# A change to a kernel

A Trainium2 kernel in raw Bass. Each change is traced through the code before it is run; then its result is given, and at the end why.

## The inputs

From the reference program:

~~~python
D_MODEL = 1024
BATCH = 1
SEQ = 4096
DEPTH = 1
CHUNK = 64
PLE_DIM = 256
GLA_HEADS = 4
GLA_DK = 64
GLA_DV = 128
GLA_WIDTH = GLA_HEADS * GLA_DV
GLA_QK = GLA_HEADS * GLA_DK
GATE_RANK = 16
GATE_TAU = 16.0
CONV_WIDTH = 512
CONV_K = 3
D_MIX = GLA_WIDTH + CONV_WIDTH
SPLITS = [GLA_QK, GLA_QK, GLA_WIDTH, GLA_WIDTH, GATE_RANK,
          CONV_WIDTH, CONV_WIDTH, CONV_WIDTH, CONV_WIDTH]
D_IN = int(sum(SPLITS))
EPS = 1e-6
kernel_name = "hybrid_gla_shortconv_block"
_drawn_inputs = setup_inputs
def setup_inputs(seed: int = 0) -> dict:
    key = jax.random.key(seed)
    ks = jax.random.split(key, 16)
    f32 = jnp.float32
    x = jax.random.normal(ks[0], (BATCH, SEQ, D_MODEL), f32)
    p = jax.random.normal(ks[1], (DEPTH, BATCH, SEQ, PLE_DIM), f32)
    norm_w = 1.0 + 0.02 * jax.random.normal(ks[2], (DEPTH, D_MODEL), f32)
    w_in = jax.random.normal(ks[3], (DEPTH, D_MODEL, D_IN), f32) * D_MODEL ** -0.5
    w_alpha_up = jax.random.normal(ks[4], (DEPTH, GATE_RANK, GLA_QK), f32) * GATE_RANK ** -0.5
    b_alpha = 0.5 + 0.1 * jax.random.normal(ks[5], (DEPTH, GLA_QK), f32)
    gla_norm_w = 1.0 + 0.02 * jax.random.normal(ks[6], (DEPTH, GLA_DV), f32)
    conv_w = jax.random.normal(ks[7], (DEPTH, CONV_K, CONV_WIDTH), f32) * CONV_K ** -0.5
    conv_b = 0.02 * jax.random.normal(ks[8], (DEPTH, CONV_WIDTH), f32)
    w_out = jax.random.normal(ks[9], (DEPTH, D_MIX, D_MODEL), f32) * D_MIX ** -0.5
    w_ple = jax.random.normal(ks[10], (DEPTH, PLE_DIM, D_MODEL), f32) * PLE_DIM ** -0.5
    w_ple_gate = jax.random.normal(ks[11], (DEPTH, D_MODEL, D_MODEL), f32) * D_MODEL ** -0.5
    b_ple_gate = 0.02 * jax.random.normal(ks[12], (DEPTH, D_MODEL), f32)
    final_norm_w = 1.0 + 0.02 * jax.random.normal(ks[13], (D_MODEL,), f32)
    return {"x": x, "p": p, "norm_w": norm_w, "w_in": w_in, "w_alpha_up": w_alpha_up,
            "b_alpha": b_alpha, "gla_norm_w": gla_norm_w, "conv_w": conv_w, "conv_b": conv_b,
            "w_out": w_out, "w_ple": w_ple, "w_ple_gate": w_ple_gate, "b_ple_gate": b_ple_gate,
            "final_norm_w": final_norm_w}
def setup_inputs(seed=0):
    import zlib
    import numpy as np
    out = dict(_drawn_inputs(seed))
    spreads = {}
    factors = {'norm_w': 2.899,
     'b_alpha': 3.218,
     'gla_norm_w': 178.832,
     'conv_b': 67.267,
     'b_ple_gate': 200.0,
     'final_norm_w': 20.592,
     'w_ple_gate': 30.256,
     'p': 7.363,
     'w_ple': 7.373}
    for name, (base, spread) in spreads.items():
        noise = np.random.default_rng([zlib.crc32(name.encode()), seed]).standard_normal(out[name].shape)
        drawn = base * np.exp(spread * noise) if base else spread * noise
        out[name] = __import__('jax').numpy.asarray(drawn.astype(out[name].dtype))
    for name, factor in factors.items():
        out[name] = (out[name] * factor).astype(out[name].dtype)
    return out
~~~

## The kernel

This version passes the check below. Parts that the changes do not touch are left out, as marked.

~~~python
from contextlib import ExitStack
import concourse.bass as bass
from concourse import mybir
P = 128
D_MODEL, SEQ = 1024, 4096
TB = 512
NB = SEQ // TB
KT = D_MODEL // P
HEADS, DK, DV = 4, 64, 128
QK, RANK, CHUNK = HEADS * DK, 16, 64
KA = QK + RANK
TT = TB // P
NCH = TB // CHUNK
# ... lines 14 to 23 stand in the diff
F32R = mybir.dt.float32r
ACT = mybir.ActivationFunctionType
ALU = mybir.AluOpType
GLA = 0
SUM_ROWS = P // TT
LOG_EXP = "natural_log_exp_and_others"
V_NORM, V_GLA, V_CW, V_CB, V_BG, V_FIN = 0, 8, 9, 21, 25, 33
N_VEC = 41
W_KA, W_V, W_Q, W_G, N_W = 0, 4, 8, 10, 14
# ... lines 33 to 35 left out
NP = NB // 2
# ... lines 37 to 40 left out
A_BANK = (2, 0, 1, 5)
C_BANK = (6, 3, 4, 7)
# ... lines 43 to 46 left out
RESULT = ((0, 0), (1, 1), (1, 0), (0, 1))
# ... lines 48 to 52 left out
C_RING = (6, 3)
PLE_RING = (4, 7)
# ... lines 55 to 61 stand in the diff
PREP_STORES = (1, 1, 2, 2, 1, 7)
PLAIN = ((P1, 0, 0), (P2, 0, 1), (P4, 1, 1))
# ... lines 64 to 69 left out
def build(nc, xb, pb, w_ka, w_in, w_out, w_gate, w_ple, w_up, b_alpha, vectors, masks,
          out, y_scratch, h_scratch, n_scratch, w_scratch, g_scratch):
    with ExitStack() as ctx:
        def sb(name, shape, dt=F32):
            return ctx.enter_context(nc.sbuf_tensor(name, shape, dt))
        def sem(name):
            return ctx.enter_context(nc.semaphore(name))
        def over(name, shape, at, dt=F32):
            return nc.alloc_sbuf_tensor_at(name, shape, dt, offset=at)
        ps = [ctx.enter_context(nc.psum_tensor(f"bank{i}", [P, 512], F32)) for i in range(8)]
# ... lines 80 to 82 left out
        XH = sb("XH", [P, KT, TB], F32R)
        xl_at = (nc.sbuf_base + 31) // 32 * 32
        XL = sb("XL", [P, KT, TB], F32R)
        at = (nc.sbuf_base + 31) // 32 * 32
        sb("region", [P, 78080 // 4])
        vec = sb("vec", [P, N_VEC])
        eps = sb("eps", [P, 1])
        mask_at = (nc.sbuf_base + 31) // 32 * 32
        mask = sb("mask", [P, P + 2])
        ones = sb("ones", [P, P], F32R)
        gamma = sb("gamma", [P, 2, NCH])
# ... lines 94 to 99 stand in the diff
        KAH = over("KAH", [P, KT, KA], w_at + 8 * BIG, F32R)
        KAL = over("KAL", [P, KT, KA], w_at + 8 * BIG + KT * KA * 4, F32R)
        qg_at = w_at + 8 * BIG + 2 * KT * KA * 4
        QG = over("QG", [P, 6, 2, KT, P], qg_at, F32R)
        L = over("L", [P, TT, QK], qg_at + 12 * BIG)
        v_sb = over("v_sb", [P, TT, HEADS * DV], qg_at + 13 * BIG)
        bias = over("bias", [P, QK], qg_at + 15 * BIG)
        wup = over("wup", [UP, QK], qg_at + 15 * BIG + QK * 4, F32R)
        ident = over("ident", [P, P], qg_at + 15 * BIG + 2 * QK * 4)
        RQ = over("RQ", [P, 4, 4, TB], at)
        raw = over("raw", [P, KT, TB], at)
        prep_at = at + 8 * ROW
        stage = over("stage", [P, 2, D_MODEL], prep_at)
# ... lines 113 to 121 left out
        ka_sb = over("ka_sb", [P, TT, KA], ka_at)
        sq_at = ka_at + TT * KA * 4
        sq = over("sq", [P, 2, TB], sq_at)
        L_hi = over("L_hi", [P, 2, 2 * QK], sq_at, F32R)
        r_at = sq_at + 2 * ROW
        R = over("R", [P, TB], r_at)
# ... lines 128 to 131 left out
        q_diag = [q_diag0, over("q_diag1", [P, NCH, 2, CHUNK], qd_at + 6 * ROW)]
        sg_at = qd_at + 8 * ROW
        sg = over("sg", [P, HEADS, TB], sg_at)
# ... lines 135 to 137 left out
        rt = over("rt", [P, TB], sg_at + 5 * ROW)
# ... lines 139 to 142 left out
        EA = over("EA", [P, 4, TB], at + 16 * ROW)
# ... lines 144 to 154 left out
        PL = over("PL", [P, 2, PLE_K, TB], w_at + 40 * ROW, F32R)
        PH = over("PH", [P, 2, PLE_K, TB], w_at + 44 * ROW, F32R)
        WPH = over("WPH", [P, PLE_K, KT, P], w_at + 48 * ROW, F32R)
# ... lines 158 to 165 left out
        first_squares = over("first_squares", [P, KT, TB], qg_at)
        early_ka = [L[:].rearrange("p t c -> p (t c)"), tmp[:].rearrange("p i c -> p (i c)")]
        early_v3 = over("early_v3", [P, 3, D_MODEL], sg_at)
        early_v = [early_v3[:, 0], early_v3[:, 1], early_v3[:, 2], y_sb[:].rearrange("p i c -> p (i c)")]
        consts_loaded = sem("consts_loaded")
# ... lines 171 to 177 stand in the diff
        v_lo = sem("v_lo")
# ... lines 179 to 187 stand in the diff
        x_free = sem("x_free")
        tile_done = [sem("tile_done_gla")]
        x_sq = sem("x_sq")
# ... lines 191 to 193 left out
        x_mean = sem("x_mean")
        x_root = sem("x_root")
        x_rstd = sem("x_rstd")
        n_stored = sem("n_stored")
        evacuated = sem("evacuated")
# ... lines 199 to 268 left out
        def wait_tile(eng, phase, b, i):
            if i == TILES[phase] - 1:
                eng.wait_ge(x_free, 8 * (8 * phase + b + 1))
            else:
                eng.wait_ge(tile_done[phase], (TILES[phase] - 1) * b + i + 1)
        def ka_place(b, t):
            return t if is_first(b) else t + 1
        def v_place(b, t):
            return 4 + t if is_first(b) or t > 0 else 0
# ... lines 278 to 292 left out
        def is_first(b):
            return isinstance(b, int) and b == 0
# ... lines 295 to 355 left out
                    eng.wait_ge(prep_stored[i], 16 * 4 * (3 * PREP_STORES[i] + LATE_STORES[i]))
# ... lines 357 to 364 stand in the diff
                sp.dma_start(n_scratch[b], raw[:]).then_inc(n_stored, 16)
            def store_heads(b):
                for h in range(HEADS):
                    sp.wait_ge(head_step, 2 * (4 * b + h) + H_DONE)
                    tokens = slice(h % 2 * TB // 2, (h % 2 + 1) * TB // 2)
                    sp.dma_start(y_scratch[b, :, h // 2 * 2:h // 2 * 2 + 2, tokens],
                                 y_sb[:, h % 2].rearrange("p (h t) -> p h t", h=2)).then_inc(y_stored[h % 2], 16)
# ... lines 372 to 379 stand in the diff
                    store_n(b + 1)
# ... lines 381 to 383 left out
            def first_weights():
                wait_prepared(sp, 1)
                wait_tile(sp, GLA, NB - 1, 7)
# ... lines 387 to 509 left out
            def gate(p):
# ... lines 511 to 531 left out
                stream_weights(p, 7 + P1)
# ... lines 533 to 558 stand in the diff
            store_heads(NB - 1)
# ... lines 560 to 577 left out
        def _(pool):
            pool.memset(ones[:].bitcast(F32), 1.0).then_inc(memsets, 1)
            pool.memset(eps[:], EPS).then_inc(memsets, 1)
            pool.memset(hist[:, NCH - 1], 0.0).then_inc(memsets, 1)
            for pair in range(2):
# ... lines 583 to 603 stand in the diff
                if n == W_V:
                    pool.wait_ge(ka_lo, 2)
# ... lines 606 to 618 stand in the diff
            def combine(n, ph, made, to, a, b, op):
# ... lines 620 to 622 left out
            def split(n, ph, q, made, i, j, hi_before):
                buf, hi = buffers_of(ph)
# ... lines 625 to 850 left out
        def _(pe):
            def big_tile(phase, b, i, acc_ap, products, after=None, waits=None):
                step = 8 * phase + b
                last = i == TILES[phase] - 1
                for k in range(KT):
# ... lines 856 to 860 left out
                    mm = nc.tensor.matmul(acc_ap, hl[0], hl[1], start=False, stop=(k == KT - 1))
                    if last:
                        mm.then_inc(x_free, 1)
                    elif k == KT - 1:
                        mm.then_inc(tile_done[phase], 1)
                    if after is not None:
                        after(k)
# ... lines 868 to 878 stand in the diff
                    nc.tensor.matmul(ka_bank, XH[:, k, tok], KAH[:, k], start=(k == 0), stop=False)
                    nc.tensor.matmul(ka_bank, XH[:, k, tok], KAL[:, k], start=False, stop=False)
# ... lines 881 to 887 stand in the diff
                mm.then_inc(tile_done[GLA], 1)
            def halfway(small):
                return lambda k: small() if k == 3 else None
# ... lines 891 to 895 left out
            def mean_of_split(bank, hi, lo):
                nc.tensor.matmul(ps[bank][:], ones[:], hi, start=True, stop=False)
                return nc.tensor.matmul(ps[bank][:], ones[:], lo, start=False, stop=True)
# ... lines 899 to 919 stand in the diff
                return ps[MAIN[i % 3]]
            def ka_tile(b, t, after=None):
                tok = slice(t * P, t * P + P)
# ... lines 923 to 967 stand in the diff
                big_tile(GLA, b, v_place(b, t), bank,
                         lambda k: ((XH[:, k, tok], VH[:, :, k]), (XH[:, k, tok], VL[:, :, k]),
                                    (XL[:, k, tok], VH[:, :, k])), after)
            def gla_tile(b, i, n, after=None, waits=None):
                weights(b, n)
                big_tile(GLA, b, i, main_bank(b, i)[:], stationary_w(QG[:, n - W_Q]), after, waits)
            def pair_out(b, pair, c):
                half = c // (NCH // 2)
# ... lines 976 to 987 left out
            def head_stat(b, h):
# ... lines 989 to 997 left out
                mean_of_split(SMALL, sum_hi[:], hsq_lo[:]).then_inc(head_mean, 1)
# ... lines 999 to 1005 stand in the diff
                    mm = nc.tensor.transpose(ps[SMALL][0:UP, t * P:t * P + P], a_rep[:, t], ident[:])
                mm.then_inc(aT_done, 1)
            def logits(b, i):
                for t in range(2 * i, 2 * i + 2):
                    mm = nc.tensor.matmul(ps[SMALL][:, (t % 2) * QK:(t % 2) * QK + QK],
                                          aT[:, t * P:t * P + P], wup[:], start=True, stop=True)
                mm.then_inc(z_done, 1)
# ... lines 1013 to 1048 left out
            def gla(b):
                tail = not is_first(b)
                def second_logits():
                    pe.wait_ge(z_ready, 2 * b + 1)
                    logits(b, 1)
# ... lines 1054 to 1065 left out
                if tail:
# ... lines 1067 to 1078 left out
                    logits(b, 0)
                    v_tile(b, 2, halfway(second_logits))
# ... lines 1081 to 1097 stand in the diff
                if is_last(b):
                    free_small()
                else:
                    pe.wait_ge(x_root, b + 2)
# ... lines 1102 to 1286 left out
            def turn_over(count):
                bank = ps[DS_BANK[0]][:].rearrange("p (i c) -> p i c", i=TT)
# ... lines 1289 to 1299 stand in the diff
                step(g)
# ... lines 1301 to 1303 left out
        def _(act):
            def split_hi(step, src):
                for k in range(KT):
                    act.wait_ge(n_ready, 8 * step + k + 1)
# ... lines 1308 to 1310 left out
            def x_squares(s, ks):
                for k in ks:
                    if k % 2 == 0:
                        act.wait_ge(raw_loaded[k // 2], 16 * (s + 1))
                    act.wait_ge(x_sum, 7 * (s - 1) + (max(1, k - 2) if k >= 2 else 0))
                    if k == 0 and not (isinstance(s, int) and s < 2):
                        act.wait_ge(cum_done, 2 * (s - 1))
                    nc.scalar.activation(sq[:, k % 2], raw[:, k], ACT.Square).then_inc(x_sq, 1)
            def x_sum_out(s):
                act.wait_ge(x_sum, 7 * s)
                nc.scalar.activation(sum_hi[:], R[:], ACT.Copy).then_inc(x_sum_hi, 1)
            def x_rms(s):
                act.wait_ge(x_mean, s + 1)
                nc.scalar.activation(R[:], ps[SMALL][:], ACT.Ln, bias=eps[:], scale=1.0 / D_MODEL).then_inc(
# ... lines 1325 to 1342 stand in the diff
            def ka_out(b, t):
                if not is_first(b):
# ... lines 1345 to 1359 stand in the diff
                wait_tile(act, GLA, b, 8 + t)
                for odd in range(2):
                    rows = slice(DK * odd, DK * odd + DK)
                    mm = nc.scalar.activation(
                        q_diag[t][rows, :, odd], ps[MAIN[(8 + t) % 3]][rows, :].rearrange("p (c t) -> p c t", c=NCH),
                        ACT.Copy, scale=DK ** -0.5)
                mm.then_inc(evacuated, 1)
# ... lines 1367 to 1373 stand in the diff
                    act.wait_ge(head_mean, 4 * b + h)
                nc.scalar.activation(hsq[:], ps[O_BANK[h % 2]][:], ACT.Square)
                nc.scalar.activation(sum_hi[:], ps[O_BANK[h % 2]][:], ACT.Square).then_inc(head_sq, 1)
            def head_rms(b, h):
# ... lines 1378 to 1383 stand in the diff
                nc.scalar.activation(rt[:], rt[:], ACT.Exp, scale=-0.5).then_inc(head_rstd, 1)
            def a_out(b):
# ... lines 1386 to 1388 left out
                nc.scalar.activation(aT[:], ps[SMALL][0:UP, :], ACT.Copy).then_inc(aT_hi, 1)
# ... lines 1390 to 1407 left out
            def gla(b):
                tail = not is_first(b)
                nxt = not is_last(b)
                if tail:
# ... lines 1412 to 1429 left out
                    if nxt:
                        x_squares(b + 1, (6, 7))
# ... lines 1432 to 1444 stand in the diff
                if tail:
                    head_rms(b - 1, 3)
# ... lines 1447 to 1457 stand in the diff
                g_out(b, 0)
# ... lines 1459 to 1607 left out
            def gate(p):
# ... lines 1609 to 1670 left out
                nc.scalar.preload_act_table_set(LOG_EXP)
# ... lines 1672 to 1710 stand in the diff
            act.wait_ge(up_loaded, 48)
            nc.scalar.activation(wup[:], wup_raw[:], ACT.Copy).then_inc(up_hi, 1)
# ... lines 1713 to 1718 left out
        def _(dve):
# ... lines 1720 to 1798 left out
            def state(b, ch):
                dve.wait_ge(ds_done, NCH * b + GROUP * (ch // GROUP + 1))
                if ch == 0:
                    dve.wait_ge(gamma_ready, 2 * b + 2)
                    if not is_first(b):
                        dve.wait_ge(o_done, HEADS * b)
                if not (is_first(b) and ch == 0):
                    dve.wait_ge(s_updated, 2 * (NCH * b + ch))
                for f in range(2):
                    nc.vector.scalar_tensor_tensor(out=hist[:, ch, f], in0=hist[:, (ch - 1) % NCH, f],
# ... lines 1809 to 1814 stand in the diff
                if tail:
# ... lines 1816 to 1838 left out
                split_decay(b, 0)
# ... lines 1840 to 1849 stand in the diff
                if nxt:
# ... lines 1851 to 1862 stand in the diff
                if s == 7 * ALL_STEPS:
                    return
                for h in range(2):
                    dve.wait_ge(sx_hi, 2 * s + h + 1)
                    k = slice(slot(s) + 2 * h, slot(s) + 2 * h + 2)
                    nc.vector.tensor_tensor(XL[:, k], RQ[:, OPERAND[s % 7], 2 * h:2 * h + 2], XH[:, k].bitcast(F32),
                                            ALU.subtract).then_inc(sx_lo, 1)
# ... lines 1870 to 2081 left out
            def gate(p):
# ... lines 2083 to 2130 left out
                gate_mix(p, 14)
                final_norm(p, 1, (2,))
# ... lines 2133 to 2176 stand in the diff
            over_blocks(dve, gla, apart=2)
            block_lo(0)
# ... lines 2179 to 2206 left out
    masks = np.concatenate([(same & (r[:, None] > r[None, :])) / tau,
                            ((r[:, None] // CHUNK) == np.arange(2)[None, :]) / tau, np.eye(P)],
                           axis=1).astype(np.float32)
# ... lines 2210 to 2216 left out
        "w_in": tiles(np.concatenate([v, q, g, conv], axis=1)), "w_out": tiles(np.asarray(w_out)[0]),
# ... lines 2218 to 2226 left out
    args.append(nc.dram_tensor("n_scratch", (NB, P, KT, TB), F32).ap())
# ... lines 2228 to 2233 left out
~~~

## The check

Each version is built for the chip and then run in the instruction-level simulator with its race detector on. The run must end, and the outputs must be finite and agree with the reference within bounds. A version can fail by a data race, a semaphore race, a deadlock, NaN or inf, wrong values, a read of memory that it has not written, or a refusal by the build. The simulator fills memory that was never written with NaN and refuses most reads of bytes that still belong to an earlier tile. The race detector takes semaphore waits and drains, with what follows from them, as order. Queue order serves between TensorE's matmuls and transposes, except in the row-tile case below; on another engine it does not order a compute instruction's write after an earlier compute instruction's read, whatever the distance. It also counts as data races, when nothing orders them, two engines on one PSUM bank and 32-partition quadrant, reads included; two matmuls from different row tiles of one tiling mode into one bank and quadrant; and two Pool instructions in which different Q7 cores both read or both write the same 16 partitions, the cores being counted from each operand's start partition. A wait on an engine's compute instruction covers its earlier compute instructions. Most reads of SBUF or PSUM bytes last written under another tensor's name are refused, padding included.

## Change 1, to the kernel above

~~~diff
--- before.py
+++ after.py
@@ -14,10 +14,8 @@
 PLE_K = 2
 UP = 96
 EPS = 1e-6
-FIRST_AHEAD = 2
-AHEAD_OF_MEAN, AHEAD_OF_KEYS = 10, 8
+AHEAD_OF_KEYS = 10
 V_BY_DVE = 4
-HALF_A, HALF_B = slice(0, TB // 2), slice(TB // 2, TB)
 BIG = D_MODEL * 4
 ROW = TB * 4
 F32 = mybir.dt.float32
@@ -55,7 +53,8 @@
 MAIN = (0, 1, 2)
 O_BANK = (3, 4)
 DS_BANK = (5, 6)
-FIRST_ROOT = (3, 4)
+FIRST_KEYS = (6, 3, 5, 0)
+V_BY_ACT = 2
 SMALL = 7
 H_SCALED, H_DONE = 1, 2
 TILES = {GLA: 14}
@@ -94,6 +93,7 @@
         suffix = over("suffix", [P, P], mask_at, F32R)
         member = mask[:, P:P + 2]
         member_of = sb("member_of", [P, SUM_ROWS])
+        tok_rstd = sb("tok_rstd", [P, TT])
         WC = over("WC", [P, 7, 4, 2, 4, P], w_at, F32R)
         VH = over("VH", [P, 4, KT, P], w_at, F32R)
         VL = over("VL", [P, 4, KT, P], w_at + 4 * BIG, F32R)
@@ -171,7 +171,8 @@
         vec_loaded = sem("vec_loaded")
         memsets = sem("memsets")
         stage_loaded = [sem(f"stage_loaded{i}") for i in range(2)]
-        early_loaded = [sem(f"early_loaded{i}") for i in range(6)]
+        early_loaded = [sem(f"early_loaded{i}") for i in range(4)]
+        key_loaded = [sem(f"key_loaded{i}") for i in range(4)]
         w_hi = sem("w_hi")
         ka_hi = sem("ka_hi")
         v_hi = sem("v_hi")
@@ -179,9 +180,9 @@
         w_ready = sem("w_ready")
         ka_lo = sem("ka_lo")
         raw_loaded = [sem(f"raw_loaded{i}") for i in range(4)]
-        first_loaded = [sem(f"first_loaded{i}") for i in range(4)]
-        first_sq, first_mean, first_root = (sem(f"first_{i}") for i in ("sq", "mean", "root"))
-        first_rstd, first_n, first_hi, first_lo = (sem(f"first_{i}") for i in ("rstd", "n", "hi", "lo"))
+        first_row, ident_loaded, first_half_stored = (sem(i) for i in ("first_row", "ident_loaded", "first_half_stored"))
+        first_sq, first_sum, first_scaled = (sem(f"first_{i}") for i in ("sq", "sum", "scaled"))
+        tok_done, tok_ready, v_hi_late = (sem(i) for i in ("tok_done", "tok_ready", "v_hi_late"))
         n_ready = sem("n_ready")
         x_hi = sem("x_hi")
         x_lo = sem("x_lo")
@@ -357,8 +358,8 @@
         block = ctx.enter_context(nc.Block())
         @block.sync
         def _(sp):
-            def load_raw(dst, src, step):
-                for c in range(4):
+            def load_raw(dst, src, pairs):
+                for c in pairs:
                     sp.dma_start(dst[:, 2 * c:2 * c + 2], src[:, 2 * c:2 * c + 2]).then_inc(raw_loaded[c], 16)
             def store_n(b):
                 sp.wait_ge(n_ready, 8 * (b + 1))
@@ -372,8 +373,14 @@
             def gla(b):
                 if not is_last(b):
                     sp.wait_ge(x_lo, 8 * (b + 1))
-                    sp.wait_ge(n_stored, 16 * (b + 1))
-                    load_raw(raw, xb[b + 1], b + 1)
+                    if is_first(b):
+                        sp.wait_ge(first_half_stored, 16)
+                        load_raw(raw, xb[1], range(2))
+                        sp.wait_ge(n_stored, 16)
+                        load_raw(raw, xb[1], range(2, 4))
+                    else:
+                        sp.wait_ge(n_stored, 16 * (b + 1))
+                        load_raw(raw, xb[b + 1], range(4))
                 if not is_first(b):
                     store_heads(b - 1)
                 if not is_last(b):
@@ -533,26 +540,22 @@
                 load_p(p + 1, 1)
                 stream_weights(p, 7 + P6)
                 stream_weights(p, 7 + P7)
-            for c in range(4):
-                sp.dma_start(raw[:, 2 * c:2 * c + 2, HALF_A], xb[0, :, 2 * c:2 * c + 2, HALF_A]).then_inc(
-                    first_loaded[c], 16)
+            sp.dma_start(raw[:, 0], xb[0, :, 0]).then_inc(first_row, 16)
             sp.dma_start(vec[:], vectors).then_inc(vec_loaded, 16)
-            for i in range(2):
-                sp.dma_start(early_ka[i][:, 0:2 * KA], w_ka[:, 4 + 2 * i:6 + 2 * i].rearrange("p k c -> p (k c)")).then_inc(
-                    early_loaded[i], 16)
-            for c in range(4):
-                sp.dma_start(raw[:, 2 * c:2 * c + 2, HALF_B], xb[0, :, 2 * c:2 * c + 2, HALF_B]).then_inc(
-                    raw_loaded[c], 16)
+            sp.dma_start(raw[:, 1], xb[0, :, 1]).then_inc(raw_loaded[0], 16)
+            load_raw(raw, xb[0], range(1, 4))
+            sp.dma_start(ident[:], masks[:, P + 2:]).then_inc(ident_loaded, 16)
+            for i in range(4):
+                sp.dma_start(early_v[i], w_in[i]).then_inc(early_loaded[i], 16)
             sp.dma_start(mask[:], masks[:, 0:P + 2]).then_inc(consts_loaded, 16)
-            sp.dma_start(ident[:], masks[:, P + 2:]).then_inc(consts_loaded, 16)
             sp.dma_start(bias[:], b_alpha).then_inc(consts_loaded, 16)
             sp.wait_ge(memsets, 6)
             for i in range(3):
                 sp.dma_start(wup_raw[32 * i:32 * i + RANK], w_up).then_inc(up_loaded, 16)
-            for i in range(4):
-                sp.dma_start(early_v[i], w_in[i]).then_inc(early_loaded[2 + i], 16)
-            sp.wait_ge(first_n, 8)
-            store_n(0)
+            sp.wait_ge(n_ready, 4)
+            sp.dma_start(n_scratch[0, :, 0:4], raw[:, 0:4]).then_inc(first_half_stored, 16)
+            sp.wait_ge(n_ready, 8)
+            sp.dma_start(n_scratch[0, :, 4:8], raw[:, 4:8]).then_inc(n_stored, 16)
             for b in range(NB):
                 gla(b)
             first_weights()
@@ -583,21 +586,31 @@
                 pool.memset(q_diag[pair][:], 0.0).then_inc(memsets, 1)
             pool.memset(wup_raw[:], 0.0).then_inc(memsets, 1)
             pool.memset(member_of[:], 0.0).then_inc(memsets, 1)
-            def source(n):
-                if n < W_V:
-                    return w_ka[:, 2 * n:2 * n + 2].rearrange("p k c -> p (k c)")
-                return w_in[n - W_V]
             def load(n):
                 if n >= W_Q + 2:
                     pool.wait_ge(w_ready, splits(n - 2))
-                src = source(n)
-                pool.dma_start(stage[:, n % 2, 0:src.shape[1]], src).then_inc(stage_loaded[n % 2], 16)
-            load(0)
-            load(1)
-            for n in range(2):
-                pool.wait_ge(stage_loaded[n], 16)
-                pool.tensor_scalar(KAH[:, 2 * n:2 * n + 2], stage[:, n, 0:2 * KA].rearrange("p (k c) -> p k c", k=2),
-                                   1.0, 0.0, ALU.mult, ALU.add).then_inc(w_hi, 1)
+                pool.dma_start(stage[:, n % 2], w_in[n - W_V]).then_inc(stage_loaded[n % 2], 16)
+            def key_hi(n):
+                pool.wait_ge(key_loaded[n], 16)
+                src = stage[:, n, 0:2 * KA] if n < 2 else early_ka[n - 2][:, 0:2 * KA]
+                pool.tensor_scalar(KAH[:, 2 * n:2 * n + 2], src.rearrange("p (k c) -> p k c", k=2),
+                                   1.0, 0.0, ALU.mult, ALU.add).then_inc(ka_hi, 1)
+            def pair_of_squares(n):
+                pool.wait_ge(first_sq, n + 1)
+                pool.tensor_tensor(first_squares[:, 2 * n], first_squares[:, 2 * n], first_squares[:, 2 * n + 1],
+                                   ALU.add).then_inc(first_sum, 1)
+            key_hi(0)
+            key_hi(1)
+            pair_of_squares(0)
+            key_hi(2)
+            pair_of_squares(1)
+            key_hi(3)
+            pair_of_squares(2)
+            pair_of_squares(3)
+            for i in range(V_BY_ACT, 4):
+                pool.wait_ge(early_loaded[i], 16)
+                pool.tensor_scalar(VH[:, i], early_v[i].rearrange("p (k c) -> p k c", k=KT),
+                                   1.0, 0.0, ALU.mult, ALU.add).then_inc(v_hi_late, 1)
             for n in range(W_V, N_W):
                 if W_Q < n < N_W - 1:
                     load(n + 1)
@@ -606,13 +619,14 @@
                     load(W_Q)
                     load(W_Q + 1)
                     pool.wait_ge(v_lo, V_BY_DVE)
+                    pool.wait_ge(x_mean, 1)
                 if W_Q - V_BY_DVE <= n < W_Q:
                     continue
-                pool.wait_ge(stage_loaded[n % 2], 16 * (n // 2 - 2))
+                pool.wait_ge(stage_loaded[n % 2], 16 * (n // 2 - 3))
                 hi, lo = QG[:, n - W_Q, 0], QG[:, n - W_Q, 1]
                 src = stage[:, n % 2].rearrange("p (k c) -> p k c", k=KT)
                 pool.tensor_scalar(hi, src, 1.0, 0.0, ALU.mult, ALU.add).then_inc(w_hi, 1)
-                pool.wait_ge(w_hi, n - W_Q + 3)
+                pool.wait_ge(w_hi, n - W_Q + 1)
                 pool.tensor_tensor(lo, src, hi.bitcast(F32), ALU.subtract).then_inc(w_ready, 1)
             def buffers_of(ph):
                 return (PB, prep_hi) if ph < 3 else (PB_late, hi_late)
@@ -868,11 +882,11 @@
             def first_tiles(b, after, between):
                 tok = slice(0, P)
                 step = 8 * GLA + b
-                v_bank = main_bank(b, 0)[:, :].rearrange("p (s c) -> p s c", s=4)
+                first_bank = main_bank(b, 0)[:, :].rearrange("p (s c) -> p s c", s=4)
                 for k in range(KT):
                     pe.wait_ge(x_hi, 8 * step + k + 1)
-                    nc.tensor.matmul(v_bank, XH[:, k, tok], VH[:, :, k], start=(k == 0), stop=False)
-                    nc.tensor.matmul(v_bank, XH[:, k, tok], VL[:, :, k], start=False, stop=False)
+                    nc.tensor.matmul(first_bank, XH[:, k, tok], VH[:, :, k], start=(k == 0), stop=False)
+                    nc.tensor.matmul(first_bank, XH[:, k, tok], VL[:, :, k], start=False, stop=False)
                     after(k)
                 ka_bank = main_bank(b, 1)[:, 0:KA]
                 for k in range(KT):
@@ -881,7 +895,7 @@
                 between()
                 for k in range(KT):
                     pe.wait_ge(x_lo, 8 * step + k + 1)
-                    mm = nc.tensor.matmul(v_bank, XL[:, k, tok], VH[:, :, k], start=False, stop=(k == KT - 1))
+                    mm = nc.tensor.matmul(first_bank, XL[:, k, tok], VH[:, :, k], start=False, stop=(k == KT - 1))
                 mm.then_inc(tile_done[GLA], 1)
                 for k in range(KT):
                     mm = nc.tensor.matmul(ka_bank, XL[:, k, tok], KAH[:, k], start=False, stop=(k == KT - 1))
@@ -899,21 +913,21 @@
             def x_stats(s):
                 pe.wait_ge(x_split, s)
                 mean_of_split(SMALL, sum_hi[:], R_lo[:]).then_inc(x_mean, 1)
-            def add_first_square(half, k, squared):
-                pe.wait_ge(squared, k + 1)
-                return nc.tensor.matmul(ps[SMALL][:, half], ones[:].bitcast(F32), first_squares[:, k, half],
-                                        start=(k == 0), stop=(k == KT - 1), skip_group_check=True)
-            def add_second_squares(k):
-                if k > 3:
-                    return
-                if k == 0:
-                    pe.wait_ge(first_root, 1)
-                add_first_square(HALF_B, 2 * k, x_sq)
-                mm = add_first_square(HALF_B, 2 * k + 1, x_sq)
-                if k == 3:
-                    mm.then_inc(x_mean, 1)
+            def first_stats():
+                for n in range(KT // 2):
+                    pe.wait_ge(first_sum, n + 1)
+                    mm = nc.tensor.matmul(ps[SMALL][:], ones[:].bitcast(F32), first_squares[:, 2 * n],
+                                          start=(n == 0), stop=(n == KT // 2 - 1))
+                mm.then_inc(x_mean, 1)
+            def token_logs():
+                pe.wait_ge(ident_loaded, 16)
+                pe.wait_ge(x_root, 1)
+                for t in range(TT):
+                    mm = nc.tensor.matmul(ps[SMALL][:, 2 * t:2 * t + 2], R[:, t * P:t * P + P], ident[:, 0:2],
+                                          start=True, stop=True)
+                mm.then_inc(tok_done, 1)
             def main_bank(b, i):
-                if i >= 3:
+                if i >= 6 or i >= 3 and not is_first(b):
                     pe.wait_ge(evacuated, 14 * b + i - 2)
                 elif not is_first(b):
                     pe.wait_ge(evacuated, 14 * b - (1, 0, 2)[i] if i != 2 else 14 * b - 2)
@@ -923,45 +937,36 @@
                 big_tile(GLA, b, ka_place(b, t), main_bank(b, ka_place(b, t))[:, 0:KA],
                          lambda k: ((XH[:, k, tok], KAH[:, k]), (XH[:, k, tok], KAL[:, k]),
                                     (XL[:, k, tok], KAH[:, k])), after)
-            def key_pair(half, after):
-                b = 0
-                tiles = range(2 * half, 2 * half + 2)
-                banks = [main_bank(b, ka_place(b, t))[:, 0:KA] for t in tiles]
-                tokens = [slice(t * P, t * P + P) for t in tiles]
+            def first_keys():
+                tokens = [slice(t * P, t * P + P) for t in range(TT)]
+                banks = [ps[i][:, 0:KA] for i in FIRST_KEYS]
                 for k in range(KT):
-                    if half == 0:
-                        if k % 2 == 0:
-                            pe.wait_ge(ka_lo, k // 2 + 1)
-                        pe.wait_ge(first_hi, k + 1)
-                    else:
-                        pe.wait_ge(x_hi, k + 1)
+                    if k % 2 == 0:
+                        pe.wait_ge(ka_lo, k // 2 + 1)
+                    pe.wait_ge(x_hi, k + 1)
                     for acc_ap, tok in zip(banks, tokens):
                         nc.tensor.matmul(acc_ap, XH[:, k, tok], KAH[:, k], start=(k == 0), stop=False)
                         nc.tensor.matmul(acc_ap, XH[:, k, tok], KAL[:, k], start=False, stop=False)
-                    if half == 0:
-                        pe.wait_ge(first_lo, k + 1)
-                    else:
-                        pe.wait_ge(x_lo, k + 1)
+                    pe.wait_ge(x_lo, k + 1)
                     for acc_ap, tok in zip(banks, tokens):
                         mm = nc.tensor.matmul(acc_ap, XL[:, k, tok], KAH[:, k], start=False, stop=(k == KT - 1))
                         if k == KT - 1:
                             mm.then_inc(tile_done[GLA], 1)
-                    after(k)
             def first_v_tile(b, after):
                 tok = slice(0, P)
-                bank = main_bank(b, v_place(b, 0))[:, :].rearrange("p (s c) -> p s c", s=4)
-                pe.wait_ge(v_hi, 4)
+                bank = ps[MAIN[v_place(b, 0) % 3]][:, :].rearrange("p (s c) -> p s c", s=4)
+                pe.wait_ge(v_hi, V_BY_ACT)
+                pe.wait_ge(v_hi_late, 4 - V_BY_ACT)
                 for k in range(KT):
                     nc.tensor.matmul(bank, XH[:, k, tok], VH[:, :, k], start=(k == 0), stop=False)
                     nc.tensor.matmul(bank, XL[:, k, tok], VH[:, :, k], start=False, stop=False)
-                after()
+                    after(k)
                 pe.wait_ge(v_lo, V_BY_DVE)
                 for k in range(KT):
                     mm = nc.tensor.matmul(bank, XH[:, k, tok], VL[:, :, k], start=False, stop=(k == KT - 1))
                 mm.then_inc(tile_done[GLA], 1)
             def v_tile(b, t, after=None):
                 if is_first(b):
-                    pe.wait_ge(ka_lo, W_V)
                     pe.wait_ge(v_lo, V_BY_DVE)
                 tok = slice(t * P, t * P + P)
                 bank = main_bank(b, v_place(b, t))[:, :].rearrange("p (s c) -> p s c", s=4)
@@ -999,7 +1004,7 @@
             def turn_a(b):
                 pe.wait_ge(evacuated, 14 * b + ka_place(b, 3) + 1)
                 if is_first(b):
-                    pe.wait_ge(x_root, 1)
+                    pe.wait_ge(tok_ready, 1)
                 else:
                     pe.wait_ge(head_root, 4 * (b - 1) + 2)
                 for t in range(TT):
@@ -1081,17 +1086,16 @@
                     v_tile(b, 3, lambda k: head_stat(b - 1, 2) if k == 2 else None)
                     head_stat(b - 1, 3)
                 else:
-                    key_pair(0, add_second_squares)
-                    key_pair(1, lambda k: None)
-                    pe.wait_ge(consts_loaded, 48)
+                    first_keys()
+                    first_stats()
+                    first_v_tile(b, lambda k: token_logs() if k == 5 else None)
+                    v_tile(b, 1, halfway(lambda: turn_a(b)))
+                    pe.wait_ge(consts_loaded, 32)
                     pe.wait_ge(suffix_ready, 2)
-                    first_v_tile(b, lambda: turn_a(b))
                     pe.wait_ge(up_ready, 1)
                     pe.wait_ge(aT_ready, b + 1)
                     logits(b, 0)
-                    v_tile(b, 1)
-                    second_logits()
-                    v_tile(b, 2)
+                    v_tile(b, 2, halfway(second_logits))
                     v_tile(b, 3)
                 gla_tile(b, 8, W_Q)
                 gla_tile(b, 9, W_Q + 1, halfway(next_stats))
@@ -1289,11 +1293,6 @@
                 for _ in range(count):
                     nc.tensor.matmul(bank, ones[:], ones[:].unsqueeze(1).broadcast_to([P, TT, P]), start=True, stop=True)
             pe.wait_ge(memsets, 1)
-            turn_over(AHEAD_OF_MEAN)
-            pe.wait_ge(memsets, 5)
-            for k in range(KT):
-                mm = add_first_square(HALF_A, k, first_sq)
-            mm.then_inc(first_mean, 1)
             turn_over(AHEAD_OF_KEYS)
             over_blocks(pe, gla, apart=2)
             for g in range(STEPS):
@@ -1325,18 +1324,21 @@
                     x_root, 1)
                 act.wait_ge(x_root, s + 1)
                 nc.scalar.activation(R[:], R[:], ACT.Exp, scale=-0.5).then_inc(x_rstd, 1)
-            def first_square(half, loaded, ks, done):
-                for k in ks:
-                    if k % 2 == 0:
-                        act.wait_ge(loaded[k // 2], 16)
-                    nc.scalar.activation(first_squares[:, k, half], raw[:, k, half], ACT.Square).then_inc(done, 1)
-            def first_rms(half, mean, root, rstd):
-                act.wait_ge(mean, 1)
-                nc.scalar.activation(R[:, half], ps[SMALL][:, half], ACT.Ln, bias=eps[:], scale=1.0 / D_MODEL
-                                     ).then_inc(root, 1)
-                act.wait_ge(root, 1)
-                nc.scalar.activation(ps[FIRST_ROOT[half is HALF_B]][:, half], R[:, half], ACT.Exp, scale=-0.5).then_inc(
-                    rstd, 1)
+            def first_squares_of(n):
+                nc.scalar.activation(first_squares[:, 2 * n:2 * n + 2], raw[:, 2 * n:2 * n + 2], ACT.Square).then_inc(
+                    first_sq, 1)
+            def first_rms():
+                act.wait_ge(x_mean, 1)
+                nc.scalar.activation(R[:], ps[SMALL][:], ACT.Ln, bias=eps[:], scale=1.0 / D_MODEL).then_inc(x_root, 1)
+                act.wait_ge(x_root, 1)
+                act.wait_ge(tok_done, 1)
+                nc.scalar.activation(tok_rstd[:], ps[SMALL][:, 0:2 * TT].rearrange("p (t c) -> p t c", c=2)[:, :, 0],
+                                     ACT.Exp, scale=-0.5).then_inc(tok_ready, 1)
+                act.wait_ge(v_lo, 4)
+                nc.scalar.activation(rt[:], R[:], ACT.Exp, scale=-0.5).then_inc(x_rstd, 1)
+                act.wait_ge(tok_ready, 1)
+            def token_scale(b, t):
+                return tok_rstd[:, t:t + 1] if is_first(b) else 1.0
             def evacuate(b, i, dst, src, func=ACT.Copy, scale=1.0):
                 wait_tile(act, GLA, b, i)
                 nc.scalar.activation(dst, src, func, scale=scale).then_inc(evacuated, 1)
@@ -1345,15 +1347,16 @@
                     act.wait_ge(ds_done, NCH * b)
                     act.wait_ge(kdec, 2 * b)
                 wait_tile(act, GLA, b, ka_place(b, t))
-                bank = ps[MAIN[ka_place(b, t) % 3]]
-                nc.scalar.activation(ka_sb[:, t, 0:QK], bank[:, 0:QK], ACT.Copy)
+                bank = ps[FIRST_KEYS[t] if is_first(b) else MAIN[ka_place(b, t) % 3]]
+                scale = token_scale(b, t)
+                nc.scalar.activation(ka_sb[:, t, 0:QK], bank[:, 0:QK], ACT.Copy, scale=scale)
                 nc.scalar.activation(a_rep[:, t].rearrange("p (i r) -> p i r", r=RANK),
                                      bank[:, QK:KA].unsqueeze(1).broadcast_to([P, UP // RANK, RANK]),
-                                     ACT.Copy).then_inc(evacuated, 1)
+                                     ACT.Copy, scale=scale).then_inc(evacuated, 1)
             def v_out(b, t):
                 if not is_first(b):
                     act.wait_ge(ds_done, NCH * b)
-                evacuate(b, v_place(b, t), v_sb[:, t], ps[MAIN[v_place(b, t) % 3]][:])
+                evacuate(b, v_place(b, t), v_sb[:, t], ps[MAIN[v_place(b, t) % 3]][:], scale=token_scale(b, t))
             def q_out(b, t):
                 if not is_first(b):
                     act.wait_ge(o_done, HEADS * b)
@@ -1367,7 +1370,11 @@
             def g_out(b, h):
                 if not is_first(b):
                     act.wait_ge(head_step, 2 * (4 * (b - 1) + h // 2 * 2 + 1) + H_DONE)
-                evacuate(b, 10 + h, sg[:, h], ps[MAIN[(10 + h) % 3]][:], ACT.Silu)
+                if is_first(b):
+                    act.wait_ge(first_scaled, h + 1)
+                    nc.scalar.activation(sg[:, h], sg[:, h], ACT.Silu).then_inc(evacuated, 1)
+                else:
+                    evacuate(b, 10 + h, sg[:, h], ps[MAIN[(10 + h) % 3]][:], ACT.Silu)
             def head_squares(b, h):
                 act.wait_ge(o_done, 4 * b + h + 1)
                 if h > 0:
@@ -1378,6 +1385,8 @@
                 act.wait_ge(head_mean, 4 * b + h + 1)
                 if h > 0:
                     act.wait_ge(head_step, 2 * (4 * b + h - 1) + H_SCALED)
+                elif is_first(b):
+                    act.wait_ge(first_scaled, HEADS)
                 nc.scalar.activation(rt[:], ps[SMALL][:], ACT.Ln, bias=eps[:], scale=1.0 / DV).then_inc(
                     head_root, 1)
                 act.wait_ge(head_root, 4 * b + h + 1)
@@ -1432,13 +1441,10 @@
                     head_squares(b - 1, 3)
                     head_rms(b - 1, 2)
                 else:
-                    ka_out(b, 2)
-                    ka_out(b, 3)
                     a_out(b)
-                    x_squares(b + 1, range(4))
                     v_out(b, 0)
-                    x_squares(b + 1, range(4, 8))
                     v_out(b, 1)
+                    x_squares(b + 1, range(8))
                 v_out(b, 2)
                 log_sigmoid(b)
                 log_sigmoid_ln(b)
@@ -1447,11 +1453,13 @@
                 if nxt:
                     x_sum_out(b + 1)
                 v_out(b, 3)
-                q_out(b, 0)
+                if tail:
+                    q_out(b, 0)
                 if nxt:
                     x_rms(b + 1)
                 rows_out(b)
-                q_out(b, 1)
+                if tail:
+                    q_out(b, 1)
                 gamma_out(b)
                 decay_out(b, 0)
                 decay_out(b, 1)
@@ -1672,39 +1680,32 @@
                 last_square(2)
                 last_square(3)
                 out_rms(p, 0)
-            def key_hi(i):
-                act.wait_ge(early_loaded[i], 16)
-                nc.scalar.activation(KAH[:, 2 * i + 4:2 * i + 6],
-                                     early_ka[i][:, 0:2 * KA].rearrange("p (k c) -> p k c", k=2),
-                                     ACT.Copy).then_inc(ka_hi, 1)
             def value_hi(tiles):
                 for i in tiles:
-                    act.wait_ge(early_loaded[2 + i], 16)
+                    act.wait_ge(early_loaded[i], 16)
                     nc.scalar.activation(VH[:, i], early_v[i].rearrange("p (k c) -> p k c", k=KT), ACT.Copy).then_inc(
                         v_hi, 1)
+            for n in range(4):
+                dst = stage[:, n, 0:2 * KA] if n < 2 else early_ka[n - 2][:, 0:2 * KA]
+                act.dma_start(dst, w_ka[:, 2 * n:2 * n + 2].rearrange("p k c -> p (k c)")).then_inc(
+                    key_loaded[n], 16)
+            nc.scalar.preload_act_table_set(LOG_EXP)
             act.wait_ge(memsets, 5)
-            nc.scalar.preload_act_table_set(LOG_EXP)
-            first_square(HALF_A, first_loaded, range(KT), first_sq)
-            first_rms(HALF_A, first_mean, first_root, first_rstd)
+            act.wait_ge(vec_loaded, 16)
             for k in range(KT):
-                act.wait_ge(first_n, k + 1)
-                nc.scalar.activation(XH[:, k, HALF_A], raw[:, k, HALF_A], ACT.Copy).then_inc(first_hi, 1)
-                if k == 0 or k == 3:
-                    key_hi(k // 3)
-                if 0 < k < 5:
-                    first_square(HALF_B, raw_loaded, range(2 * k - 2, 2 * k), x_sq)
-                if k == 5:
-                    value_hi((0,))
-            first_rms(HALF_B, x_mean, x_root, x_rstd)
-            value_hi((1,))
-            for k in range(KT):
-                act.wait_ge(n_ready, k + 1)
-                nc.scalar.activation(XH[:, k, HALF_B], raw[:, k, HALF_B], ACT.Copy).then_inc(x_hi, 1)
-                if k < 2:
-                    ka_out(0, k)
-                elif k in (3, 5):
-                    value_hi((2 + k // 5,))
-            act.wait_ge(consts_loaded, 48)
+                if k == 0:
+                    act.wait_ge(first_row, 16)
+                elif k == 1 or k % 2 == 0:
+                    act.wait_ge(raw_loaded[k // 2], 16)
+                nc.scalar.activation(XH[:, k], raw[:, k], ACT.Copy, scale=vec[:, V_NORM + k:V_NORM + k + 1]).then_inc(
+                    x_hi, 1)
+                if k % 2 == 1:
+                    first_squares_of(k // 2)
+            value_hi(range(V_BY_ACT))
+            first_rms()
+            for t in range(TT):
+                ka_out(0, t)
+            act.wait_ge(consts_loaded, 32)
             nc.scalar.activation(suffix[:], mask[:, 0:P], ACT.Copy).then_inc(suffix_ready, 1)
             act.wait_ge(memsets, 7)
             nc.scalar.activation(member_of[:, 0:2], member, ACT.Copy).then_inc(suffix_ready, 1)
@@ -1809,6 +1810,22 @@
                                                    scalar=gamma[:, f, ch:ch + 1],
                                                    in1=ps[DS_BANK[ch % 2]][:, ds_cols(ch, f)],
                                                    op0=ALU.mult, op1=ALU.add).then_inc(s_updated, 1)
+            def scale_q(t):
+                wait_tile(dve, GLA, 0, 8 + t)
+                dve.wait_ge(evacuated, 8 + t)
+                for odd in range(2):
+                    rows = slice(DK * odd, DK * odd + DK)
+                    mm = nc.vector.scalar_tensor_tensor(
+                        out=q_diag[t][rows, :, odd],
+                        in0=ps[MAIN[(8 + t) % 3]][rows, :].rearrange("p (c t) -> p c t", c=NCH), scalar=DK ** -0.5,
+                        in1=rt[rows, :].rearrange("p (c t) -> p c t", c=NCH), op0=ALU.mult, op1=ALU.mult)
+                mm.then_inc(evacuated, 1)
+            def scale_g(h):
+                wait_tile(dve, GLA, 0, 10 + h)
+                if h == 0:
+                    dve.wait_ge(v_lo, V_BY_DVE)
+                nc.vector.tensor_tensor(sg[:, h], ps[MAIN[(10 + h) % 3]][:], rt[:], ALU.mult).then_inc(
+                    first_scaled, 1)
             def gla(b):
                 tail = not is_first(b)
                 nxt = not is_last(b)
@@ -1840,10 +1857,16 @@
                 split_decay(b, 1)
                 if tail:
                     head(b - 1, 3)
+                else:
+                    scale_q(0)
                 if nxt:
                     dve.wait_ge(x_rstd, b + 2)
                     normalise(b + 1, range(0, 4))
+                if not tail:
+                    scale_q(1)
                 decay_k(b, 0)
+                if not tail:
+                    scale_g(0)
                 if nxt:
                     normalise(b + 1, range(4, 5))
                 decay_k(b, 1)
@@ -1851,12 +1874,18 @@
                     normalise(b + 1, range(5, 6))
                 for ch in range(GROUP):
                     state(b, ch)
+                if not tail:
+                    scale_g(1)
                 if nxt:
                     normalise(b + 1, range(6, 8))
                 for ch in range(GROUP, NCH):
                     state(b, ch)
+                if not tail:
+                    scale_g(2)
                 if nxt:
                     split_lo(b + 1, raw, range(6))
+                    if not tail:
+                        scale_g(3)
                     split_squares(b, 0)
                     split_lo(b + 1, raw, range(6, 8))
             def block_lo(s):
@@ -2133,44 +2162,36 @@
                 gate_mix(p, 15)
                 final_norm(p, 0)
             def key_low(n):
-                if n < 2:
-                    dve.wait_ge(w_hi, n + 1)
-                    src = stage[:, n, 0:2 * KA]
-                else:
-                    dve.wait_ge(ka_hi, n - 1)
-                    src = early_ka[n - 2][:, 0:2 * KA]
+                dve.wait_ge(ka_hi, n + 1)
+                src = stage[:, n, 0:2 * KA] if n < 2 else early_ka[n - 2][:, 0:2 * KA]
                 k = slice(2 * n, 2 * n + 2)
                 nc.vector.tensor_tensor(KAL[:, k], src.rearrange("p (k c) -> p k c", k=2), KAH[:, k].bitcast(F32),
                                         ALU.subtract).then_inc(ka_lo, 1)
-            def first_normalise(half, k, done):
-                nc.vector.scalar_tensor_tensor(out=raw[:, k, half], in0=raw[:, k, half],
-                                               scalar=vec[:, V_NORM + k:V_NORM + k + 1],
-                                               in1=ps[FIRST_ROOT[half is HALF_B]][:, half],
-                                               op0=ALU.mult, op1=ALU.mult).then_inc(done, 1)
-            def first_low(half, k, hi_done, done):
-                dve.wait_ge(hi_done, k + 1)
-                nc.vector.tensor_tensor(XL[:, k, half], raw[:, k, half], XH[:, k, half].bitcast(F32),
-                                        ALU.subtract).then_inc(done, 1)
+            def first_low(k):
+                dve.wait_ge(x_hi, k + 1)
+                nc.vector.scalar_tensor_tensor(out=XL[:, k], in0=raw[:, k], scalar=vec[:, V_NORM + k:V_NORM + k + 1],
+                                               in1=XH[:, k].bitcast(F32), op0=ALU.mult, op1=ALU.subtract).then_inc(
+                    x_lo, 1)
+            def first_normalise(k):
+                nc.vector.scalar_tensor_tensor(out=raw[:, k], in0=raw[:, k],
+                                               scalar=vec[:, V_NORM + k:V_NORM + k + 1], in1=rt[:],
+                                               op0=ALU.mult, op1=ALU.mult).then_inc(n_ready, 1)
             dve.wait_ge(memsets, 5)
             dve.wait_ge(vec_loaded, 16)
-            dve.wait_ge(first_rstd, 1)
-            for k in range(KT + FIRST_AHEAD):
-                if k < KT:
-                    first_normalise(HALF_A, k, first_n)
-                if k % 2 == 1 and k < KT:
+            for k in range(KT):
+                if k % 2 == 0:
                     key_low(k // 2)
-                if k >= FIRST_AHEAD:
-                    first_low(HALF_A, k - FIRST_AHEAD, first_hi, first_lo)
-            dve.wait_ge(x_rstd, 1)
-            for k in range(KT + FIRST_AHEAD):
-                if k < KT:
-                    first_normalise(HALF_B, k, n_ready)
-                if k >= FIRST_AHEAD:
-                    first_low(HALF_B, k - FIRST_AHEAD, x_hi, x_lo)
-            for i in range(4 - V_BY_DVE, 4):
-                dve.wait_ge(v_hi, i + 1)
+                first_low(k)
+            for i in range(4):
+                if i < V_BY_ACT:
+                    dve.wait_ge(v_hi, i + 1)
+                else:
+                    dve.wait_ge(v_hi_late, i - V_BY_ACT + 1)
                 nc.vector.tensor_tensor(VL[:, i], early_v[i].rearrange("p (k c) -> p k c", k=KT),
                                         VH[:, i].bitcast(F32), ALU.subtract).then_inc(v_lo, 1)
+            dve.wait_ge(x_rstd, 1)
+            for k in range(KT):
+                first_normalise(k)
             dve.wait_ge(up_hi, 1)
             rows = slice(64, 64 + RANK)
             nc.vector.tensor_tensor(wup[rows], wup_raw[rows], wup[rows].bitcast(F32), ALU.subtract).then_inc(up_ready, 1)
~~~

### Trace

1. Hunks in order.
- Constants: FIRST_AHEAD, AHEAD_OF_MEAN and the halves go, AHEAD_OF_KEYS becomes 10, and FIRST_KEYS = (6, 3, 5, 0) and V_BY_ACT = 2 arrive.
- Buffers and semaphores: tok_rstd, key_loaded, first_row, ident_loaded, first_half_stored, first_sum, first_scaled, tok_done, tok_ready, v_hi_late.
- SP: `load_raw` takes pairs; block 0 loads whole rows; n_scratch[0] is stored in two halves.
- Pool: does all four KAH chunks, four square sums and VH 2..3; the counts on stage_loaded and w_hi are lowered.
- PE: first_keys, first_stats and token_logs replace key_pair and add_first_square; turn_a moves.
- ACT: XH is made from raw times norm weight; squares go to first_sq; rms is deferred to tok_rstd and rt; ka and v evacuation is scaled.
- DVE: first_low, scale_q, scale_g and a late first_normalise.

2. Arithmetic of the deferral. XH = raw·w rounded, and XL = raw·w − XH. Keys and values have tokens on partitions, so `scale=tok_rstd[:, t:t+1]` is the right factor. q and g have tokens on the free axis, and `in1=rt[...]` multiplies there. g is scaled before Silu. token_logs computes R.T @ ident[:, 0:2], whose column 0 is R's partition 0 for each token, and the Exp reads `[:, :, 0]` of pairs. The values agree.

3. Can first_keys collide with other banks? It uses 6, 3, 5 and 0. turn_over uses bank 5 on the same engine. first_stats uses bank 7. first_v_tile is place 4, bank 1; v_tile 1 is place 5, bank 2, first used there. v_tile 2 is place 6, bank 0, and waits evacuated ≥ 4, which is ka_out(3) reading bank 0. Tile 7 waits for 5, tile 8 for 6, tile 11 for 9. For tile 13 the 11th increment is g_out(0), behind first_scaled 1, hence behind DVE's read of bank 1. These hold.

4. evacuated now has two incrementing engines. scale_q(0) waits `evacuated, 8 + t` = 8, scale_q(1) waits 9, and g_out(0) waits first_scaled 1, which DVE issues after scale_q(1). The total stays 14 and the order is fixed.

5. SMALL bank in block 0: first_stats writes it, ACT's Ln reads it and raises x_root, token_logs waits x_root 1, ACT waits tok_done, and turn_a waits tok_ready 1. Each handover between PE and ACT has its wait.

6. Does rt overlap early data? early_v3 spans sg_at to sg_at + 6 ROW, and rt lies at sg_at + 5 ROW, inside early_v[2]. `act.wait_ge(v_lo, 4)` stands before the rt write, and v_lo 4 follows DVE's reads and, through v_hi_late, Pool's. Later head_rms(0, 0) waits first_scaled 4 before overwriting rt.

7. Pool counts. Stage chunks for n = 8 and 9 wait 16·(4−3) = 16, and n = 10 waits 32. w_hi: n = 8 waits 1. first_squares shares qg_at with QG, and `pool.wait_ge(x_mean, 1)` comes before the first QG write. ka_lo ≥ 2 frees both stage halves. These match.

8. SP counts. raw_loaded[0] gets 16 from raw[:, 1], and rows 2..7 bring the others to 16; block 1 brings each to 32, which x_squares(1) waits for as 16·(1+1). Stores: n_ready 4 then 8, first_half_stored 16, n_stored 16. The first half store is ordered before the stores of later blocks, because SP waits for it in gla(0).

9. Which block-0 increments were removed together with the removed code? n_ready, x_hi and x_lo are still 8 each; x_mean, x_root and x_rstd are 1 each; ka_lo is 4. That leaves x_sq. The old ACT loop, for k = 1..4, ran `first_square(HALF_B, raw_loaded, range(2 * k - 2, 2 * k), x_sq)`, with `.then_inc(done, 1)` for each row: ks 0,1; 2,3; 4,5; 6,7, so eight increments of x_sq. The new first_squares_of increments only `first_sq`, four times. No new line in the diff increments x_sq in block 0.

10. Does anything still count on those eight? The two removed x_sq waits (in add_second_squares) served block 0 only. x_squares(s) for s ≥ 1 still ends in `.then_inc(x_sq, 1)`. The sums of sq[:, k % 2] into R, which raise x_sum, stand in left-out lines that the diff does not alter. Their exact wait is not printed. In the passing version, though, x_sq was already 8 before block 1's first square, so row k of block s is proved written only at 8·s + k + 1. A smaller threshold, such as 8·(s−1) + k + 1, would have been met by block 0's increments and would have left the read of sq unordered against ACT's write, which the race detector reports. So the surviving wait is 8·s + something.

11. Run block 1 now. ACT issues x_squares(1, range(8)). k = 0 waits x_sum ≥ 0 and x_sq becomes 1. k = 1 waits x_sum ≥ max(1, k−2) only for k ≥ 2, thus 0, and x_sq becomes 2. k = 2 needs x_sum ≥ 7·0 + 1 = 1. The first sum needs rows 0 and 1, formerly x_sq ≥ 10. x_sq stands at 2 and no increment comes except from ACT, which is stopped at k = 2. The summing engine waits for 10 and ACT waits for x_sum 1: a cycle.

12. Could another increment rescue it? x_sq's increments come from x_squares and the removed first_square alone among printed lines. A left-out incrementer would have been counted in the old total as well, so the deficit of eight stays. With ACT stopped, v_out(0, 2) never runs, evacuated stays at 6, and PE stops at main_bank(0, 9), which needs 7.

13. Remaining places. g_out(3) needs scale_g(3), which follows split_lo(1, raw, range(6)); ACT's order of split_hi and g_out is left out, so this cannot be settled. Early_v loads moved before the memsets wait; their bytes cannot be those of hist or q_diag, since in the old order the late load would have destroyed the memsets.

14. Weighing. No race was found ahead of the first block's squares. The missing eight x_sq increments stop block 1's statistics on every schedule. The only uncertainty is that the sum's wait is unprinted and is inferred from the passing version. The forecast is a hang.

Verdict before the run: it deadlocks (chance of passing: 10 in 100).

### Result

The version deadlocked.

~~~text
DeadlockException: Deadlock detected!
simulate(): machine quiescent with 32 timeline(s) still parked — deadlock:
  core 0 I-11628: parked on SemWait { wait: SyncWait { sync_type: semaphore, id: 138, ant_name: Some("x_sum"), wait_mode: sem_ge_imm, wait_value: Some(1), wait_reg: None }, receive_overhead_ns: 8 }
  core 0 I-14084: parked on SemWait { wait: SyncWait { sync_type: semaphore, id: 137, ant_name: Some("x_sq"), wait_mode: sem_ge_imm, wait_value: Some(10), wait_reg: None }, receive_overhead_ns: 7 }
  core 0 I-148: parked on SemWait { wait: SyncWait { sync_type: semaphore, id: 132, ant_name: Some("n_ready"), wait_mode: sem_ge_imm, wait_value: Some(16), wait_reg: None }, receive_overhead_ns: 0 }
  core 0 I-1686: parked on SemWait { wait: SyncWait { sync_type: semaphore, id: 134, ant_name: Some("x_lo"), wait_mode: sem_ge_imm, wait_value: Some(64), wait_reg: None }, receive_overhead_ns: 8 }
  core 0 I-2957: parked on SemWait { wait: SyncWait { sync_type: semaphore, id: 145, ant_name: Some("evacuated"), wait_mode: sem_ge_imm, wait_value: Some(7), wait_reg: None }, receive_overhead_ns: 29 }
[cut]
~~~

## Trying a fix

Steps 9 to 11 found it: the wait for `x_sq` 10 is the first sum of block 1, stopped at 2; `x_sum` 1 is row 2 of `x_squares`, and `evacuated` 7 is `main_bank(0, 9)`. Block 0 must again supply eight increments, one per row.

~~~diff
--- before.py
+++ after.py
@@ -182,5 +182,5 @@
         raw_loaded = [sem(f"raw_loaded{i}") for i in range(4)]
         first_row, ident_loaded, first_half_stored = (sem(i) for i in ("first_row", "ident_loaded", "first_half_stored"))
-        first_sq, first_sum, first_scaled = (sem(f"first_{i}") for i in ("sq", "sum", "scaled"))
+        first_sum, first_scaled = (sem(f"first_{i}") for i in ("sum", "scaled"))
         tok_done, tok_ready, v_hi_late = (sem(i) for i in ("tok_done", "tok_ready", "v_hi_late"))
         n_ready = sem("n_ready")
@@ -597,5 +597,5 @@
                                    1.0, 0.0, ALU.mult, ALU.add).then_inc(ka_hi, 1)
             def pair_of_squares(n):
-                pool.wait_ge(first_sq, n + 1)
+                pool.wait_ge(x_sq, 2 * n + 2)
                 pool.tensor_tensor(first_squares[:, 2 * n], first_squares[:, 2 * n], first_squares[:, 2 * n + 1],
                                    ALU.add).then_inc(first_sum, 1)
@@ -1326,6 +1326,6 @@
                 nc.scalar.activation(R[:], R[:], ACT.Exp, scale=-0.5).then_inc(x_rstd, 1)
             def first_squares_of(n):
-                nc.scalar.activation(first_squares[:, 2 * n:2 * n + 2], raw[:, 2 * n:2 * n + 2], ACT.Square).then_inc(
-                    first_sq, 1)
+                for k in range(2 * n, 2 * n + 2):
+                    nc.scalar.activation(first_squares[:, k], raw[:, k], ACT.Square).then_inc(x_sq, 1)
             def first_rms():
                 act.wait_ge(x_mean, 1)
~~~

Four calls with two rows each restore eight increments, so two squares of block 1 reach 10. Pool waits for 2, 4, 6 and 8 before each pair; all increments come from ACT in order, so none can stand in for an earlier one. Printed totals of the other block 0 counters agree. The remaining risk is a hidden cycle between `scale_q`, `scale_g(3)` and left-out ACT or PE order, which this hang kept from running. Chance of passing: 66 in 100.

The patched version passed the check.

The run confirms the patch: with `x_sq` raised once per row in block 0, the check passes; the patched version was not run on a chip. It also bears out the printed totals, and the feared cycle through left-out ACT or PE order did not appear. The patch cures the fault. It gives up one detail of the change: four two-row squares become eight one-row squares. Block 1 needs only eight increments ahead of its own; raising one per row is this patch's choice. The lines that sum the squares are left out, so their threshold is known from the message and not from the code.

## Why change 1 failed

The deciding rule comes from the code: a cumulative wait needs every increment counted in its threshold. Before the change, block 0's eight squares in `first_square` supplied the part of block 1's threshold that block 1 does not raise itself. A chip would hang too, because the counts leave both waits unsatisfiable; the Trainium skill's page on debugging hangs lists unsatisfiable semaphore waits as a cause. Not run on a chip.

The trace in hindsight. The forecast of a deadlock was right. Steps 9 and 11 decided it, and both hold: the one listed the increments lost with the removed loop, the other ran the counts. Step 10 inferred the unprinted threshold from the passing version, and the message confirms it; step 12's stop of `evacuated` is confirmed as well. Step 13 left the order of `split_hi` and `g_out` open and argued indirectly about the early loads; the patched version keeps both, so the check finds no fault there.

To carry over. When a change replaces the first trip of a loop with special code, list each semaphore the removed instructions raised and compare its total with the cumulative thresholds that later trips still use, even where the first trip's own waits went too.
